# A change to a kernel

A Trainium2 kernel in Tile. Each change is traced through the code before it is run; then its result is given, and at the end why.

## The inputs

From the reference program:

~~~python
D_MODEL = 1024
BATCH = 1
SEQ = 512
DEPTH = 2
N_A = DEPTH // 2
N_B = DEPTH - N_A
POOL_WINDOWS = (2, 4, 8, 16)
N_POOL_GROUPS = len(POOL_WINDOWS)
GROUP_CH = D_MODEL // N_POOL_GROUPS
HEAD_DIM = 64
N_Q_HEADS = D_MODEL // HEAD_DIM
N_KV_HEADS = 4
Q_PER_KV = N_Q_HEADS // N_KV_HEADS
WINDOW = 128
BLOCK = 128
ROPE_THETA = 10000.0
ATTN_SCALE = 1.0 / math.sqrt(HEAD_DIM)
NEG_INF = -1e30
D_FF = 2816
CONV_WIDTH = 3
RMS_EPS = 1e-6
N_MIXERS = 2
N_A_LAYERS = (DEPTH + 1) // 2
N_B_LAYERS = DEPTH // 2
NORM_EPS = 1e-5
D_FF_2 = 4 * D_MODEL
N_MOD = 6
S5_WIDTH = D_MODEL
S5_GROUP = 16
S5_GROUPS = S5_WIDTH // S5_GROUP
S5_STATE = 64
S5_CHUNK = 128
S5_DT_MIN = 0.001
S5_DT_MAX = 0.1
M2_D_INNER = 2 * D_MODEL
M2_HEADDIM = 64
M2_HEADS = M2_D_INNER // M2_HEADDIM
M2_GROUPS = 4
M2_HPG = M2_HEADS // M2_GROUPS
M2_STATE = 128
M2_CONV = 4
M2_CHUNK = 128
M2_CONV_DIM = M2_D_INNER + 2 * M2_GROUPS * M2_STATE
M2_IN_DIM = M2_D_INNER + M2_CONV_DIM + M2_HEADS
M2_DT_MIN = 0.001
def setup_inputs(seed=0):
    out = dict(first_inputs(seed))
    for name, value in second_inputs(seed + 1).items():
        if name != "x":
            out[name + "_2"] = value
    return out
def setup_inputs(seed=0):
    import zlib
    import numpy as np
    out = dict(_drawn_inputs(seed))
    spreads = {}
    factors = {'ffn_conv_b': 3.481,
     'norm_mix_g_2': 5.718,
     'norm_mlp_g_2': 3.869,
     's5_lambda_re_2': 64.0,
     's5_lambda_im_2': 64.0,
     's5_log_dt_2': 64.0,
     's5_b_re_2': 64.0,
     's5_b_im_2': 64.0,
     's5_c_re_2': 64.0,
     's5_c_im_2': 64.0,
     's5_b_glu_2': 8.0,
     'm2_conv_b_2': 43.194,
     'm2_d_2': 52.16,
     'm2_norm_g_2': 25.917}
    for name, (base, spread) in spreads.items():
        noise = np.random.default_rng([zlib.crc32(name.encode()), seed]).standard_normal(out[name].shape)
        drawn = base * np.exp(spread * noise) if base else spread * noise
        out[name] = jnp.asarray(drawn.astype(out[name].dtype))
    for name, factor in factors.items():
        out[name] = (out[name] * factor).astype(out[name].dtype)
    return out
~~~

## The kernel

This version passes the check below. Parts that the changes do not touch are left out, as marked.

~~~python
import math
from contextlib import ExitStack, contextmanager
import numpy as np
import concourse.bass as bass
import concourse.tile as tile
from concourse import mybir
from concourse._compat import with_exitstack
from concourse.masks import make_identity
F32 = mybir.dt.float32
F32R = mybir.dt.float32r
BF16 = mybir.dt.bfloat16
I32 = mybir.dt.int32
# ... lines 13 to 17 left out
P = 128
S = 512
WC = 1024
D = 1024
KD = D // P
# ... lines 23 to 50 left out
def net_kernel(ctx: ExitStack, tc: tile.TileContext, I: dict, out: bass.AP, parts=ALL):
    nc = tc.nc
    V, A, G, T = nc.vector, nc.scalar, nc.gpsimd, nc.tensor
    cst = ctx.enter_context(tc.tile_pool(name="cst", bufs=1))
    xp = ctx.enter_context(tc.tile_pool(name="xp", bufs=1))
    wp = ctx.enter_context(tc.tile_pool(name="wp", bufs=4))
# ... lines 57 to 65 left out
    def at(s="a", dt=F32):
        return ap.tile([P, S], dt, tag="a", name=nm(s))
# ... lines 68 to 71 left out
    def psmm():
        return psm.tile([P, 512], F32, tag="mm", name=nm("mm"))
    FULL = (0, S)
# ... lines 75 to 98 left out
    def load_vecs(tiles):
# ... lines 100 to 115 left out
        def turn():
            for t0, t1, rt in rows:
                pt = psmm()
# ... lines 119 to 130 left out
    def load_x():
        with tc.tile_pool(name="xld", bufs=4) as xld:
# ... lines 133 to 138 left out
            for k in range(KD):
                pt = psmm()
# ... lines 141 to 143 left out
    def wchunk(src, perm=False, gain=None, small=False, later=None):
        _, a, b = src.shape
        n = a * b
        st = wp.tile([P, WC], F32, tag="ws", bufs=3, name=nm("ws"))
        if small:
            hi, lo = at("wh", F32R), at("wl", F32R)
        else:
            hi = wp.tile([P, WC], F32R, tag="wh", name=nm("wh"))
# ... lines 152 to 161 left out
        if perm:
# ... lines 163 to 169 left out
    def chunks(W, k0, nk, c0, ncol=256, kmax=4, gain=None, **kw):
        for k in range(0, nk, kmax):
            n = min(kmax, nk - k)
            r = (k0 + k) * P
            yield wchunk(W[r:r + n * P, c0:c0 + ncol].rearrange("(k p) n -> p k n", p=P),
                         gain=gain and (gain[0], gain[1] + k), **kw) + (k, n)
    def mm3(ps, wh, wl, xh, xl, first, last):
        T.matmul(ps, wh, xh, start=first, stop=False)
        T.matmul(ps, wh, xl, start=False, stop=False)
        return T.matmul(ps, wl, xh, start=False, stop=last).ins
    def mm_chunk(ps, ch, q, xh, xl, nk, span):
        wh, wl, k0, n = ch
        qs, ts = slice(q * P, (q + 1) * P), slice(*span)
        for k in range(n):
            ins = mm3(ps, wh[:, k, qs], wl[:, k, qs], xh[k0 + k][:, ts], xl[k0 + k][:, ts],
                      k0 + k == 0, k0 + k == nk - 1)
        return ins
    def project(W, k0, nk, c0, tiles, xh, xl, evac, **kw):
        for n in range(tiles[0], tiles[1], 2):
            ps = [psmm(), psmm()]
            for ch in chunks(W, k0, nk, c0 + n * P, **kw):
                for q in range(2):
                    mm_chunk(ps[q], ch, q, xh, xl, nk, FULL)
            for q in range(2):
                evac(n + q, ps[q], FULL)
    class Held:
        def __init__(self, runs):
            self.runs, self.ch, self.ap = runs, {}, {}
# ... lines 198 to 200 left out
        def load_apart(self, i):
            W, k0, nk, c0, apart, kw = self.runs[i]
            m = nk - apart
            self.ap[i] = [(wh, wl, k + m, n) for wh, wl, k, n in chunks(
                W, k0 + m, apart, c0, **{**kw, "kmax": 512 // kw.get("ncol", 256)}, small=True)]
        def load_run(self, i):
            W, k0, nk, c0, apart, kw = self.runs[i]
            self.ch[i] = list(chunks(W, k0, nk - apart, c0, **kw))
            if i not in self.ap:
                self.load_apart(i)
            self.ch[i] += self.ap[i]
        def run(self, hf, xh, xl, evac):
            for i, (W, k0, nk, c0, apart, kw) in enumerate(self.runs):
                if i not in self.ch:
                    self.load_run(i)
                ps, nq = psmm(), kw.get("ncol", 256) // P
                for q in range(nq):
                    for ch in self.ch[i]:
                        mm_chunk(ps[:, 256 * q:256 * q + 256], ch, q, xh, xl, nk, HALVES[hf])
                for q in range(nq):
                    evac(i, q, ps[:, 256 * q:256 * q + 256], HALVES[hf])
    class Norm:
# ... lines 223 to 225 left out
        def add(self, tile_, span):
# ... lines 227 to 230 left out
            if a not in self.seen:
                self.seen.add(a)
                if span == FULL:
# ... lines 234 to 271 left out
        line = Line()
# ... lines 273 to 278 left out
    def split(src, new):
        hi, lo = new("hi", F32R), new("lo", F32R)
        split_to(hi, lo, src, FULL)
# ... lines 282 to 286 left out
    def behind(instructions):
        with ExitStack() as stack:
            for ins in instructions:
                stack.enter_context(tc.issue_after(ins))
            yield
# ... lines 292 to 377 left out
    def vecmat(pool, W, ncb, col, done, perm=False, queue=nc.gpsimd):
# ... lines 379 to 388 left out
        for cb in range(ncb):
            acc = None
            for k in range(KD):
# ... lines 392 to 398 left out
                if k % 2:
                    yield
# ... lines 401 to 405 left out
            if perm:
# ... lines 407 to 413 left out
        yield
        total(*due)
    def ada_units(pool, i):
        if not cond_set:
# ... lines 418 to 421 left out
            yield
# ... lines 423 to 426 left out
        yield from vecmat(pool, I["ada_w_2"][i], 12, lambda k: cond[:, k:k + 1], done,
                          queue=nc.sync if i else nc.gpsimd)
        if i == 0 and s5_on:
            yield from vecmat(pool, I["s5_w_in_2"][0], 2, lambda k: md(0, 0, k),
                              lambda cb, sums: V.tensor_copy(s5c[:, 4 * cb:4 * cb + 4], sums), perm=True)
    def s5_tables(pool, dr):
# ... lines 433 to 435 left out
        far, near = ([at("s5ph").rearrange("p (g t) -> p g t", t=8) for _ in range(2)] for _ in range(2))
        yield from s5_powers(pool, dr, pr, pi, cr, ci, sg, far, near)
        yield
        vr, vi = (at("s5v").rearrange("p (t g) -> p t g", t=8) for _ in range(2))
# ... lines 440 to 443 left out
        next(mats)
        for n in range(8):
            yield from s5_phasors(dr, n, far, near)
            for _ in range(5):
                next(mats)
                yield
        yield from mats
    def s5_powers(pool, dr, pr, pi, cr, ci, sg, far, near):
# ... lines 452 to 466 left out
        def scr():
            t, o = tt("scr"), iter((0, 64, 128))
            return lambda d: t[:, (lambda i: slice(i, i + 64))(next(o))].bitcast(d)
        exp_exact(dt, scr())
        yield
        G.memset(sg[:64], -1.0)
        G.memset(sg[64:], 1.0)
# ... lines 474 to 479 left out
        yield
# ... lines 481 to 488 left out
        G.memset(pr[:, 0], 1.0)
        G.memset(pi[:, 0], 0.0)
# ... lines 491 to 514 left out
        yield
        for w in (1, 2, 4):
# ... lines 517 to 520 left out
            if w > 1:
                yield
# ... lines 523 to 525 left out
        yield
# ... lines 527 to 531 left out
        def squared(z):
            o, t = next(free), tt("cm")[:, :64]
# ... lines 534 to 540 left out
        yield
        for tab in (near, far):
            G.memset(tab[0][:, :, 0:1], 1.0)
            G.memset(tab[1][:, :, 0:1], 0.0)
            for w in (1, 2, 4):
# ... lines 546 to 551 left out
                yield
    def s5_phasors(dr, n, far, near):
# ... lines 554 to 557 left out
        for i, (a, b, c, d, op) in enumerate(((fr, nr_, fi, ni_, ALU.subtract), (fr, ni_, fi, nr_, ALU.add))):
# ... lines 559 to 563 left out
            yield
    def s5_mats(pool, dr, pr, pi, vr, vi, cr, ci, sg):
# ... lines 566 to 575 left out
        def load(gb):
            g8 = slice(8 * gb, 8 * gb + 8)
            bs = pool.tile([P, 2, 8, 16], F32, tag="bs", bufs=1, name=nm("bs"))
            for e, (u, v) in enumerate(((bre, bim), (bim, bre))):
# ... lines 580 to 582 left out
            for e, (u, v) in enumerate(((cre, cim), (cim, cre))):
# ... lines 584 to 587 left out
        yield
        for gb in range(8):
# ... lines 590 to 611 left out
            yield
            for hf in range(2):
# ... lines 614 to 624 left out
                yield
                vp, t = wide(at("vp")), wide(tt("ct"))
# ... lines 627 to 630 left out
                yield
                if len(pend) > 1:
                    s5_store(pool, dr, *pend.pop(0))
        while pend:
            s5_store(pool, dr, *pend.pop(0))
            yield
    def s5_store(pool, dr, gb, hf, cp, vp, b0, dg):
# ... lines 638 to 644 left out
        pv, pk = bgps[0](), bgps[0]()
# ... lines 646 to 653 left out
        G.tensor_tensor(dd, ident[:16, :16].unsqueeze(1).broadcast_to([16, 4, 16]),
# ... lines 655 to 657 left out
    def s5_toeplitz(pool, dr):
        for n in range(8):
# ... lines 660 to 664 left out
            yield
# ... lines 666 to 668 left out
            yield
# ... lines 670 to 690 left out
    bgps = [psmm]
    def pool_layer(fp):
        ft, sq, dh, dl, ch, xt, xr, band = [], Norm(), [], [], [], [], [], []
# ... lines 694 to 696 left out
        def start():
            A.activation(rs[:, 0:1], eps1, AF.Sqrt)
            src = I["x"].rearrange("b (t p) d -> (b t) p d", p=P)
            for t in range(4):
                a = [at("xld") for _ in range(2)]
# ... lines 702 to 707 left out
            for gi in range(4):
# ... lines 709 to 712 left out
                keep = lambda a, d, base: line(G.affine_select(
                    a, a, pattern=[[d, P]], compare_op=ALU.is_ge, fill=0.0, base=base, channel_multiplier=-d))
                line(G.memset(B, 1.0 / w))
# ... lines 716 to 718 left out
                for t in range(w - 1):
                    line(G.memset(fst[:, t:t + 1], 1.0 / (t + 1)))
# ... lines 721 to 723 left out
            for n in range(0, KD, 4):
                ch.append(wchunk(wv[:, n:n + 4, :], later=S_.setdefault("split", [])))
        def banded(hf):
# ... lines 727 to 739 left out
            for t in (2 * hf, 2 * hf + 1):
                if hf == 0:
                    stats(t)
                a = at("xr"), at("xr")
# ... lines 744 to 752 left out
            for k in range(KD):
                B = band[k // 2]
                kq = slice((k % 4) * P, (k % 4) * P + P)
                ps = psmm()
# ... lines 757 to 763 left out
                if hf == 0:
                    dh.append(at("dh", F32R))
                    dl.append(at("dl", F32R))
# ... lines 767 to 778 left out
        def tail_(hf, nxt):
# ... lines 780 to 782 left out
            for n in range(0, KD, 2):
                ps = psmm()
                wh, wl = ch[n // 4]
                for q in range(2):
# ... lines 787 to 791 left out
                    if hf == 0:
                        ft.append(tt("f") if n + q < 4 else at("f"))
# ... lines 794 to 803 left out
    def ffn_layer(l, phases, late=None, rate=3):
        win, wout = I["ffn_w_in"][l], I["ffn_w_out"][l]
        S_ = {"ah": [], "al": [], "ft": [], "sq": Norm()}
        hd = Held([(win, 0, KD, c, 0, {}) for c in (0, F1)])
# ... lines 808 to 818 left out
        def glu(j, ug, uv):
# ... lines 820 to 824 left out
            hi, lo = at("hi", F32R), at("lo", F32R)
            S_["split"], _ = split_to(hi, lo, tv, FULL)
# ... lines 827 to 838 left out
        def down(n, ps, span, first, last):
            ts = slice(*span)
            ft = S_["ft"]
            if first:
                ft.append(at("f"))
# ... lines 844 to 848 left out
        def body_():
            hh, hl = S_["pre"].hi, S_["pre"].lo
            bg[0](2)
            for ph, (j0, j1) in enumerate(phases):
# ... lines 853 to 855 left out
                for j in range(j0 if ph else 2, j1, 2):
                    pp = {(i, q): psmm() for i in range(2) for q in range(2)}
                    src = [chunks(win, 0, KD, i * F1 + j * P) for i in range(2)]
                    if final and j == j1 - 2:
                        chs = [list(c) for c in src]
                        for q in range(2):
                            for i in range(2):
                                for ch in chs[i]:
                                    mm_chunk(pp[i, q], ch, q, hh, hl, KD, FULL)
                        for i in range(len(tl.runs)):
                            tl.load_apart(i)
                    else:
                        for _ in range(2):
                            for i in range(2):
                                ch = next(src[i])
                                for q in range(2):
                                    mm_chunk(pp[i, q], ch, q, hh, hl, KD, FULL)
# ... lines 873 to 887 left out
    def rope_tables():
        fr = tt("fr")[:1, :P]
        for i in range(32):
            G.memset(fr.rearrange("o (r i) -> o r i", r=4)[:, :, i:i + 1], float(ROPE_FREQ[i]))
        sgn = cst.tile([P, 1], F32, name="sgn")
        for r in range(4):
            G.memset(sgn[32 * r:32 * r + 32], 1.0 if r % 2 else -1.0)
# ... lines 895 to 900 left out
        cos, sin = at("cos"), at("sin")
# ... lines 902 to 911 left out
    def attention_layer(cp, pa, C):
# ... lines 913 to 915 left out
        def load():
            mask = cp.tile([P, 256], F32, name="mask")
            G.memset(mask, 0.0)
            G.affine_select(mask, mask, pattern=[[-1, 256]], compare_op=ALU.is_ge, fill=-1e30, base=P,
                            channel_multiplier=1)
            G.affine_select(mask, mask, pattern=[[1, 256]], compare_op=ALU.is_gt, fill=-1e30, base=0,
# ... lines 922 to 926 left out
            G.tensor_copy(by(snk, "p (g e j) -> p g e j"), by(s0, "p (g j e) -> p g e j"))
            G.tensor_scalar(nsk, snk, -1.0, None, ALU.mult)
            kz = [at("kz") for g in range(4)]
            C.update(mask=mask, snk=snk, nsk=nsk, kz=kz)
            C["kvw"] = [list(chunks(I["w_kv"], 0, KD, c0, gain=("kv_norm_g", 0))) for c0 in (0, 256)]
# ... lines 932 to 939 left out
        def keys_values(hf):
            v = lambda a: a.rearrange("p (j t) -> p j t", j=2)
            half = lambda a: a[:, slice(*HALVES[hf])].unsqueeze(1).broadcast_to([P, 2, 256])
            pk, pv = psmm(), psmm()
            for ps, chs in zip((pk, pv), C["kvw"]):
                for q in range(2):
                    for ch in chs:
                        mm_chunk(ps[:, 256 * q:256 * q + 256], ch, q, S_["pre"].hi, S_["pre"].lo, KD, HALVES[hf])
# ... lines 948 to 957 left out
        def turn_values(hf):
            vf = C["vf", hf]
            for j in range(2):
                pt = psmm()
                for n in range(2):
                    T.transpose(pt[:, n * P:(n + 1) * P], vf[:, 256 * n + j * P:256 * n + (j + 1) * P], ident)
                v2 = at("v2")[:, :256]
                V.tensor_copy(v2, pt[:, :256])
                C.setdefault("v2", []).append(v2)
        def q_proj(g):
            ps = [psmm(), psmm()]
            chs = list(chunks(I["w_q"][0], 0, KD, g * 256, gain=("mix_pre_g", 8)))
            for q in range(2):
                for ch in chs:
                    if q or ch is not chs[0]:
                        yield
                    S_["mm"] = mm_chunk(ps[q], ch, q, S_["pre"].hi, S_["pre"].lo, KD, FULL)
# ... lines 975 to 977 left out
        def o_proj(th):
# ... lines 979 to 981 left out
            for n in range(0, KD, 2):
                ps = psmm()
                chs = list(chunks(wo, 0, KD, n * P))
                for q in range(2):
                    o = ps[:, 256 * q:256 * q + 256]
                    if n + q:
                        yield
                    for ch in chs:
                        mm_chunk(o, ch, q, hi, lo, KD, (0, 256))
                    if th == 0:
                        ft.append(at("f"))
# ... lines 993 to 1000 left out
        def body_():
            st = {}
            def scores(g, n):
# ... lines 1004 to 1025 left out
                G.tensor_tensor(s[:, :, k0:], s[:, :, k0:], rd.unsqueeze(2).broadcast_to([P, 4, nk]), ALU.mult)
                st[g, n] = s
            def turn(g, n):
                s, pts = st[g, n], []
                for hf in range(0 if n else 1, 2):
                    pt = psmm().rearrange("p (r q) -> p r q", r=4)
# ... lines 1032 to 1040 left out
            def values(g, n):
                pts = st.pop((g, n))
                th = n // 2
                if n % 2 == 0:
                    ob[g, th] = at("oh", F32R), at("ol", F32R)
                po = (psn.tile([P, 512], F32, tag="n", name=nm("po")) if n % 2 else
                      pa.tile([P, 512], F32, tag="po", name=nm("po")))
                for i, (hf, pT) in enumerate(pts):
# ... lines 1049 to 1061 left out
            def filler():
                for it in list(work_):
                    if it[1] <= done:
                        if next(it[0], order) is order:
# ... lines 1066 to 1090 left out
    def mlp_layer(i):
# ... lines 1092 to 1096 left out
            r = tt("r")
            A.activation(r, ps, AF.Relu)
            squared(r)
        def squared(r):
            G.tensor_tensor(r, r, r, ALU.mult)
            hi, lo = split(r, at)
            S_["ah"].append(hi)
            S_["al"].append(lo)
            bg[0](1)
        def head(hf, pre):
            S_["pre"] = pre
            rs = S_.setdefault("r", {})
            def evac(i, q, ps, span):
                if hf == 0:
                    rs[i, q] = tt("r")
                A.activation(rs[i, q][:, slice(*span)], ps, AF.Relu)
                if hf:
                    squared(rs.pop((i, q)))
            hd.run(hf, pre.hi, pre.lo, evac)
        def down(n, ps, span, nxt=None):
            ts = slice(*span)
            V.scalar_tensor_tensor(xT[n][:, ts], ps, md(i, 5, n), xT[n][:, ts], ALU.mult, ALU.add)
            if nxt is not None:
                nxt.add(xT[n], span)
            bg[0](1)
        def body_():
            for q in range(4):
                if q:
                    S_["ah"], S_["al"] = [], []
                project(w1, 0, KD, q * 1024, (0 if q else 2 * MLP_HEAD, 8), S_["pre"].hi, S_["pre"].lo, up)
                if q < 3:
                    project(w2, q * KD, KD, 0, (0, 8), S_["ah"], S_["al"], down)
        def tail_(hf, nxt):
            ev = lambda n, ps, span: down(n, ps, span, nxt)
            if hf == 0:
                project(w2, 3 * KD, KD, 0, (0, 2), S_["ah"], S_["al"], ev)
            tl.run(hf, S_["ah"], S_["al"], lambda i, q, ps, span: ev(2 + 2 * i + q, ps, span))
        return Layer(lambda nxt: PreNorm(nxt, eps2, (i, 3, "norm_mlp_g_2")), hd.load, head, body_, tail_,
                     lambda span, nxt, pre: None)
    def s5_layer(dr, pool, pa):
        S_ = {"gh": [None] * KD, "gl": [None] * KD}
        win, wg = I["s5_w_in_2"][0], I["s5_w_glu_2"][0]
        hd = Held([(win, 0, KD, 256 * n, KD if n == 2 else 0, {"perm": True}) for n in range(S5_HEAD)])
        g3 = lambda a: a.rearrange("p (g c) -> p g c", g=8)
        U, vt, ct, rot, xs = {}, {}, {}, {}, {}
        def tabs(n):
            if n < KD:
                vt[n] = [at("vt") for _ in range(2)]
                for i in range(2):
                    nc.gpsimd.dma_start(vt[n][i], dr["tab"][n][:, 1024 + 512 * i:1536 + 512 * i])
                rot[n] = [at("rot") for _ in range(2)]
                for i in range(2):
                    nc.sync.dma_start(rot[n][i], dr["tab"][n][:, 512 * i:512 * i + 512])
        def ctabs(n):
            if n < KD:
                ct[n] = pool.tile([P, 2, 8, P], F32, tag="ct", bufs=2, name=nm("ct"))
                nc.gpsimd.dma_start(ct[n].rearrange("p i g j -> p (i g j)"), dr["tab"][n][:, 2048:])
        def u_out(n, ps, span=FULL):
            if span[0] == 0:
                U[n] = tt("usc")
            usc = U[n]
            cs = slice(span[0] // 8, span[1] // 8)
            t = tt("us")[:, :span[1] - span[0]]
            V.tensor_tensor(t, ps, S_["pre"].rs[:, slice(*span)], ALU.mult)
            a = A.activation(usc.rearrange("p (s c) -> p s c", s=8)[:, :, cs], t.rearrange("p (c s) -> p s c", s=8),
                             AF.Identity, bias=s5c[:, n:n + 1])
            S_["lastu"] = [a.ins]
            if span[1] < S:
                return
            nc.scalar.dma_start(dr["u"][n].rearrange("s (h g c) -> (h g) s c", h=16, g=8),
                                usc.rearrange("p (s c) -> p s c", s=8))
            U[n] = at("U")
            nc.sync.dma_start(U[n], dr["u"][n].rearrange("s (h j) -> (s h) j", h=16))
        def swapped(src):
            sw = tt("sw")
            A.activation(sw[:64], src[64:], AF.Copy)
            A.activation(sw[64:], src[:64], AF.Copy)
            return sw
        def states(n):
            cs, sn = rot.pop(n)
# ... lines 1177 to 1182 stand in the diff
                S_["states"] = T.matmul(pv[:, g * 64:g * 64 + w], vt[n][g // 4][:, (g % 4) * P:(g % 4) * P + P],
                                        U[n][:, g * 64:g * 64 + w], start=True, stop=True).ins
            vt.pop(n)
            sw, t1 = swapped(pv), tt("t1")
            V.tensor_tensor(t1, pv, cs, ALU.mult)
            V.tensor_tensor(sw, sw, sn, ALU.mult)
            V.tensor_tensor(t1, t1, sw, ALU.subtract)
            st = tt("st")
            V.tensor_tensor_scan(st, dec, t1, 0.0, ALU.mult, ALU.add)
# ... lines 1192 to 1199 stand in the diff
            py = pa.tile([P, 512], F32, tag="py", bufs=1, name=nm("py"))
            for g in range(8):
                w = min(P, 512 - g * 64)
                o = py[:, g * 64:g * 64 + w]
                T.matmul(o, ct[n][:, 1, g], U[n][:, g * 64:g * 64 + w], start=True, stop=False)
                S_["last"] = T.matmul(o, ct[n][:, 0, g], xs[n][:, g * 64:g * 64 + w], start=False, stop=True).ins
            ct.pop(n), U.pop(n), xs.pop(n)
            ys = tt("ys")
            A.activation(ys, py, AF.Copy)
            nc.scalar.dma_start(dr["y"][n].rearrange("g (j c) -> j g c", c=64), g3(ys))
        def gelu(n):
            yf = tt("yf")
            nc.sync.dma_start(yf, dr["y"][n].rearrange("g (h j) -> (g h) j", h=16))
            A.activation(yf, yf, AF.Gelu_apprx_tanh)
            nat = yf.rearrange("p (s c) -> p c s", s=8)
            hi, lo = at("gh", F32R), at("gl", F32R)
            c3 = lambda a: a.rearrange("p (c s) -> p c s", s=8)
            A.activation(c3(hi), nat, AF.Copy)
            G.tensor_tensor(c3(lo), nat, f(c3(hi)), ALU.subtract)
            S_["gh"][n], S_["gl"][n] = hi, lo
        def load():
            hd.load()
            tabs(0)
            ctabs(0)
            tabs(1)
        def head(hf, pre):
            S_["pre"] = pre
            hd.run(hf, pre.hi, pre.lo, lambda i, q, ps, span: u_out(2 * i + q, ps, span))
        def glu_mm(pp, chs, ks):
            for i in range(2):
                for ch in chs[i]:
                    wh, wl, k0, n = ch
                    for q in range(2):
                        for k in range(n):
                            if k0 + k in ks:
                                qs = slice(q * P, (q + 1) * P)
                                mm3(pp[2 * i + q], wh[:, k, qs], wl[:, k, qs], S_["gh"][k0 + k], S_["gl"][k0 + k],
                                    k0 + k == 0, k0 + k == KD - 1)
        def glu(n, pv, pg, span, nxt=None):
            ts = slice(*span)
            sgm = tt("sgm")[:, ts]
            A.activation(sgm, pg, AF.Sigmoid, bias=vc("s5_b_glu_2", KD + n))
            V.scalar_tensor_tensor(sgm, pv, vc("s5_b_glu_2", n), sgm, ALU.add, ALU.mult)
            V.scalar_tensor_tensor(xT[n][:, ts], sgm, md(0, 2, n), xT[n][:, ts], ALU.mult, ALU.add)
            if S_["nxt"] is not None:
                S_["nxt"].add(xT[n], span)
        def body_():
            hh, hl = S_["pre"].hi, S_["pre"].lo
            tabs(2)
            tabs(3)
            def project_u(j):
                ps = [psmm(), psmm()]
                for ch in chunks(win, 0, KD, j * P, perm=True):
                    for q in range(2):
# ... lines 1254 to 1267 stand in the diff
                if n == 0:
                    stack = ExitStack()
                    for ins in S_["lastu"]:
                        stack.enter_context(tc.issue_after(ins))
                if n < KD:
                    states(n)
                    tabs(n + 4)
                    ctabs(n + 1)
                if n == 0:
                    stack.close()
                if 0 <= n - 1 < KD:
                    outputs(n - 1)
                if 0 <= n - 2 < KD:
                    gelu(n - 2)
                if n >= 5:
                    with tc.issue_after(S_["last"]):
                        glu_mm(pp, c0, range(gk, n - 4))
                    gk = n - 4
            S_["gk"] = gk
            S_["pp"], S_["c0"] = pp, c0
        def tail_(hf, nxt):
            S_["nxt"] = nxt
            gh, gl = S_["gh"], S_["gl"]
            if hf == 0:
                glu_mm(S_["pp"], S_["c0"], range(S_["gk"], KD))
                for q in range(2):
                    glu(q, S_["pp"][q], S_["pp"][2 + q], FULL)
                for n in (2, 4):
                    pp = [psmm() for _ in range(4)]
                    cv, cg = chunks(wg, 0, KD, n * P), chunks(wg, 0, KD, D + n * P)
                    for _ in range(2):
                        for i, src in enumerate((cv, cg)):
                            ch = next(src)
                            for q in range(2):
                                mm_chunk(pp[2 * i + q], ch, q, gh, gl, KD, FULL)
                    for q in range(2):
                        glu(n + q, pp[q], pp[2 + q], FULL)
            if hf == 0:
                S_["wg"] = [list(chunks(wg, 0, KD, i * D + 6 * P)) for i in range(2)]
            pp = [psmm(), psmm()]
            for i in range(2):
                for q in range(2):
                    for ch in S_["wg"][i]:
                        mm_chunk(pp[i][:, 256 * q:256 * q + 256], ch, q, gh, gl, KD, HALVES[hf])
            for q in range(2):
                glu(6 + q, pp[0][:, 256 * q:256 * q + 256], pp[1][:, 256 * q:256 * q + 256], HALVES[hf])
        return Layer(lambda nxt: PreScale(nxt, eps2, modulate=(0, 0, "norm_mix_g_2")), load, head, body_, tail_,
                     lambda span, nxt, pre: None)
    def ssd_layer(pool, dpool, pa):
        win, wout = I["m2_w_in_2"][0], I["m2_w_out_2"][0]
        S_ = {"nxt": None}
        dtc, bc0, cc0 = 5152 - P, 2048 + 16 * P, 2048 + 20 * P
        kw8 = {"ncol": P, "kmax": KD}
        hd = Held([(win, 0, KD, c, 0, kw8) for c in (dtc, bc0, cc0)])
        tl = Held([(wout, 12, 4, n * P, 0, {}) for n in range(0, KD, 2)])
        C = {}
        Y = {}
        h8 = lambda a: a.rearrange("p (r d) -> p r d", r=8)
        def pb():
            return pa.tile([P, 512], F32, tag="b", bufs=3, name=nm("pb"))
        def load():
            tri = pool.tile([P, P], F32, name="tri")
            G.memset(tri, 0.25)
            G.affine_select(tri, tri, pattern=[[1, P]], compare_op=ALU.is_ge, fill=0.0, base=0,
                            channel_multiplier=-1)
            dtb = pool.tile([P, 1], F32, name="dtb")
            alog = pool.tile([P, 1], F32, name="alog")
            for c in range(4):
                nc.sync.dma_start(dtb[32 * c:32 * c + 32], I["m2_dt_bias_2"].rearrange("o h -> h o"))
                nc.sync.dma_start(alog[32 * c:32 * c + 32], I["m2_a_log_2"].rearrange("o h -> h o"))
            dv = pool.tile([P, 32], F32, name="dv")
            nc.sync.dma_start(dv, I["m2_d_2"].broadcast_to([P, 32]))
            na = pool.tile([P, 1], F32, name="na")
            exp_exact(alog, lambda d: pool.tile([P, 1], d, tag="sa", bufs=3, name=nm("sa")))
            V.tensor_scalar(na, alog, -1.0, None, ALU.mult)
            C.update(tri=tri, dtb=dtb, dv=dv, na=na)
            hd.load()
        def sm(name):
            return pool.tile([P, P], F32, tag=name, name=nm(name))
        def steps_dt(pd):
# ... lines 1348 to 1355 left out
            exp_exact(e, lambda d: next(it)[:, :P].bitcast(d))
# ... lines 1357 to 1377 left out
            for i, a in enumerate((dt, acs, e)):
# ... lines 1379 to 1393 left out
        def bc_evac(g, pb_, pc_):
            bf, cf, bt = at("bf"), at("cf"), at("bt")
# ... lines 1396 to 1402 left out
        def proj_bc(g):
            hh, hl = S_["pre"].hi, S_["pre"].lo
            ps = []
            for c0 in (bc0 + g * P, cc0 + g * P):
                ps.append(psmm())
                for ch in chunks(win, 0, KD, c0, **kw8):
                    mm_chunk(ps[-1], ch, 0, hh, hl, KD, FULL)
                yield
            bc_evac(g, *ps)
        def proj_x(g):
            hh, hl = S_["pre"].hi, S_["pre"].lo
            xs = Y[g]["xs"] = [at("xs") for _ in range(4)]
            for n in (0, 2):
                ps = [psmm(), psmm()]
                for ch in chunks(win, 0, KD, 2048 + g * 512 + n * P):
                    for q in range(2):
                        mm_chunk(ps[q], ch, q, hh, hl, KD, FULL)
                    yield
                for q in range(2):
# ... lines 1422 to 1426 left out
                    for c in range(4):
                        d = xs[c][:, (n + q) * P:(n + q + 1) * P]
# ... lines 1429 to 1432 left out
        def proj_z(g):
            hh, hl = S_["pre"].hi, S_["pre"].lo
            pz = [psmm() for _ in range(4)]
            for wh, wl, k0, n in chunks(win, 0, KD, g * 512, ncol=512, kmax=2):
                for t in range(4):
                    ts = slice(t * P, (t + 1) * P)
                    for k in range(n):
                        kk = k0 + k
                        T.matmul(pz[t], hh[kk][:, ts], wh[:, k], start=kk == 0, stop=False)
                        T.matmul(pz[t], hh[kk][:, ts], wl[:, k], start=False, stop=False)
                        T.matmul(pz[t], hl[kk][:, ts], wh[:, k], start=False, stop=kk == KD - 1)
                    if t % 2:
                        yield
            gate = Y[g]["gate"] = []
            for t in range(4):
                gt = at("gate")
# ... lines 1449 to 1451 left out
        def wout_steps(g):
            y = Y[g]
            for n in range(0, 8, 2):
                ps = [psmm(), psmm()]
                for ch in chunks(wout, 4 * g, 4, n * P):
                    for q in range(2):
                        mm_chunk(ps[q], ch, q, y["yh"], y["yl"], 4, FULL)
                for q in range(2):
                    o_evac(n + q, ps[q], FULL)
                yield
# ... lines 1462 to 1468 left out
        def st1(i):
# ... lines 1470 to 1486 left out
            G.tensor_tensor(ab, ab, cbm.unsqueeze(1).broadcast_to([P, 8, P]), ALU.mult)
            xd = tt("xd")
            G.tensor_tensor(h8(xd), h8(y["xs"][c]), bcast(tm[:, 0], o), ALU.mult)
            xe = None
            if c < 3:
                xe = tt("xe")
                G.tensor_tensor(h8(xe), h8(y["xs"][c]), bcast(tm[:, 2], o), ALU.mult)
            y[c] = [ab, decb, xd, xe]
        def st2(i):
# ... lines 1496 to 1514 left out
            if c < 3:
# ... lines 1516 to 1520 left out
                else:
                    G.tensor_tensor(h8(ns), h8(state), decb.unsqueeze(2).broadcast_to([P, 8, 64]), ALU.mult)
# ... lines 1523 to 1525 left out
            G.tensor_tensor(h8(sk), h8(y["xs"][c]), bcast(C["dv"], 8 * g), ALU.mult)
# ... lines 1527 to 1553 left out
        def st4(i):
# ... lines 1555 to 1558 left out
            if c == 0:
                y["yh"] = [at("yh", F32R) for _ in range(4)]
                y["yl"] = [at("yl", F32R) for _ in range(4)]
# ... lines 1562 to 1581 left out
        def run(gen, n=None):
            while n is None or n > 0:
                if next(gen, gen) is gen:
# ... lines 1585 to 1611 left out
    class Background:
        def __init__(self):
            self.gens = []
        def __call__(self, n):
            for g in list(self.gens):
                for _ in range(n):
                    if next(g, self) is self:
# ... lines 1619 to 1623 left out
    def finish(last, span, fin, gf):
        dst = out.rearrange("b (t p) d -> (b t) p d", p=P)
        for t in range(span[0] // P, span[1] // P):
# ... lines 1627 to 1629 left out
            for hf in range(2):
                pt = psmm()
# ... lines 1632 to 1689 left out
    def end_tables():
        work.drain()
        close("stk", "psb")
        bgps[0] = psmm
# ... lines 1694 to 1794 left out
~~~

## The check

Each version is built for the chip and then run in the instruction-level simulator with its race detector on. The run must end, and the outputs must be finite and agree with the reference within bounds. A version can fail by a data race, a semaphore race, a deadlock, NaN or inf, wrong values, a read of memory that it has not written, or a refusal by the build. The simulator fills memory that was never written with NaN and refuses most reads of bytes that still belong to an earlier tile. Tile gives a tile its slot at its first write; tiles of one tag take their slots in the order in which the code first writes them, while other ready work may be reordered; a deadlock over slots is found when the kernel is built.

## Change 1, to the kernel above

~~~diff
--- before.py
+++ after.py
@@ -1177,6 +1177,8 @@
             dec = tt("dec")
             G.tensor_copy(g3(dec), dr["r8"][:, 8 * n:8 * n + 8].unsqueeze(2).broadcast_to([P, 8, 64]))
             G.memset(g3(dec)[:, :, 0:1], 0.0)
+            x_ = at("xs")
+            G.memset(g3(x_)[:, :, 0:1], 0.0)
             pv = pa.tile([P, 512], F32, tag="pv", bufs=2, name=nm("pv"))
             for g in range(8):
                 w = min(P, 512 - g * 64)
@@ -1192,8 +1194,6 @@
             sw = swapped(st)
             V.tensor_tensor(st, st, cs, ALU.mult)
             V.tensor_tensor(sw, sw, sn, ALU.mult)
-            x_ = at("xs")
-            G.memset(g3(x_)[:, :, 0:1], 0.0)
             V.tensor_tensor(g3(x_)[:, :, 1:], g3(st)[:, :, :63], g3(sw)[:, :, :63], ALU.add)
             xs[n] = x_
         def outputs(n):
@@ -1254,14 +1254,25 @@
                         mm_chunk(ps[q], ch, q, hh, hl, KD, FULL)
                 for q in range(2):
                     u_out(j + q, ps[q])
+            def project_steps(j):
+                ps = [psmm(), psmm()]
+                for i, ch in enumerate(chunks(win, 0, KD, j * P, perm=True)):
+                    for q in range(2):
+                        mm_chunk(ps[q], ch, q, hh, hl, KD, FULL)
+                        if i:
+                            u_out(j + q, ps[q])
+                        yield
             for j in range(2 * S5_HEAD, KD - 2, 2):
                 project_u(j)
             pp = None
             gk = 0
             for n in range(KD + 2):
                 if n == 1:
+                    last_u = project_steps(KD - 2)
+                if 1 <= n < 5:
                     with tc.issue_after(S_["states"]):
-                        project_u(KD - 2)
+                        next(last_u, None)
+                if n == 5:
                     pp = [psmm() for _ in range(4)]
                 if n == 2:
                     c0 = [list(chunks(wg, 0, KD, c)) for c in (0, D)]
~~~

### Trace

1. The diff, hunk by hunk.
 - Hunk 1 (`states`): `x_ = at("xs")` and `G.memset(g3(x_)[:, :, 0:1], 0.0)` are added after the `dec` memset. Touches pool tag "a" and GpSimd order.
 - Hunk 2 (`states`): the same two lines are removed from below the second pair of `V.tensor_tensor` multiplies. The add into `x_` stays.
 - Hunk 3 (`body_`): a generator `project_steps(j)` is added. It takes two `psmm()` tiles, walks `chunks(win, 0, KD, j * P, perm=True)`, calls `u_out` after each matmul group when `i` is nonzero, and yields after each group. The loop makes it at `n == 1`, advances it once at n = 1 to 4, and takes `pp` at `n == 5` instead of `n == 1`. Touches PSUM tag "mm", the weight tags "ws", "wh" and the low half, and `U[6]`, `U[7]`.

2. Hunks 1 and 2: does the order of tag "a" change? Between the new and old places of `at("xs")`, `states` takes `pv` from `pa`, and `sw`, `t1`, `st` with `tt`. `swapped` also uses `tt`. No `at(...)` call lies between them, so the order of first writes in tag "a" is as before. The slot is held slightly longer. No printed call in that stretch needs another slot of this tag.

3. Are all bytes of `x_` written before `outputs` reads them? `g3` gives [128, 8, 64]. The memset covers column 0 of each of 8 groups, and `V.tensor_tensor(g3(x_)[:, :, 1:], ...)` covers columns 1 to 63. That is 512 columns, with `xs[n] = x_` after them. The memset is on GpSimd and in SBUF, a legal place. Values are unchanged.

4. Trips of the generator. KD = 8 and `kmax=4`, so `chunks` yields two chunks, A0 (k 0 to 3) and A1 (k 4 to 7), lazily, since `chunks` is a generator and `enumerate` asks for one at a time.
 - n = 1: `ps` named, A0 loaded, matmuls of A0 into `ps[0]`, yield.
 - n = 2: A0 into `ps[1]`, yield.
 - n = 3: A1 loaded now, A1 into `ps[0]`, `u_out(6, ps[0])`, yield.
 - n = 4: A1 into `ps[1]`, `u_out(7, ps[1])`, yield.
 `mm_chunk` starts at `k0 + k == 0` and stops at `k0 + k == nk - 1`, so each `ps[q]` is complete when its `u_out` is called. `U[6]` is named at n = 3 and read by `states(6)` at n = 6. `U[7]` is named at n = 4 and read at n = 7. By name, everything is set before its read.

5. Is `pp` named before its first use? `glu_mm(pp, c0, ...)` runs from `n >= 5`, and `if n == 5: pp = ...` comes earlier in the same trip. In tag "mm", the two `ps` tiles now come first and `pp`'s four later, with no other `psmm()` call in the printed loop between. `ps[0]` and `ps[1]` are two separate tiles, and two live tiles do not share a bank, so the interleaved groups cannot clear each other's written-bits. The Trainium skill states that a `first_mm` clears the bits of its whole bank in the quadrants written, which stays inside each tile here. The bank order closes, provided A1's matmuls can run.

6. Weight slots. `wp` has `bufs=4`, and `hi = wp.tile([P, WC], F32R, tag="wh", ...)` has no override, so "wh" has four slots. Each 4 x 256 chunk is one 1024-column tile. Old order of "wh" in this stretch: A0, A1, then the four chunks of `c0`. New order: A0 at n = 1. Then at n = 2, `c0 = [list(chunks(wg, 0, KD, c)) for c in (0, D)]` makes four chunks: V0 (k 0-3), V1 (k 4-7), G0 (k 0-3), G1 (k 4-7). Then A1 at n = 3.

7. Who frees a slot for A1? A0's last reader is the group at n = 2, issued in the code before `c0`. So A0's slot comes free and the four `c0` chunks can occupy all four slots. Tiles of one tag get their first writes in code order, so A1 cannot go ahead of G1. Older `hd` chunks sit earlier in the tag and cannot supply a fifth slot. A1 therefore waits for the release of one of V0, V1, G0, G1.

8. When is the first of these released? `glu_mm` reads them k by k. At n = 5 it runs range(0, 1), with k = 0. At n = 6 it runs k = 1, at n = 7 k = 2, at n = 8 k = 3, at n = 9 k = 4. V0 and G0 hold k 0 to 3, so their last read is at n = 8. V1 and G1 are read into `tail_`, by `range(S_["gk"], KD)`. The earliest release is after the n = 8 group.

9. Could that n = 8 group be reordered ahead of A1's matmuls? Its data `gh[3]`, `gl[3]` comes from `gelu(3)`, called at n = 5, and by value does not need A1. The call, however, stands under `with tc.issue_after(S_["last"])`, after `outputs(n - 1)` in the same trip. At n = 8 `S_["last"]` is the final matmul of `outputs(7)`. Both are on the tensor engine, so the edge applies. `outputs(7)` reads `U[7][:, ...]` and `xs[7]`, and `U[7]` comes from `u_out(7, ps[1])`, which reads the PSUM that A1's matmuls finish.

10. The circle is closed: A1's first write waits for V0's or G0's release; that needs the n = 8 `glu_mm`; that is queued behind `outputs(7)`; that needs `U[7]`; that needs A1. Could A1 take another tag? It is made by `wchunk` with only `perm=True`, so `small` is False and `hi` comes from "wh". The inner lines of `wchunk` are left out, but the printed allocation suffices. The n = 5 to 7 `glu_mm` calls free none of the four chunks.

11. Rest of the change: `issue_after(S_["states"])` at n = 2 to 4 names the last matmul of `states(n - 1)`, which reads `U[n - 1]` with n - 1 at most 3, so it does not depend on A1. The "ws" staging has three short-lived slots. A1's staging alone does not break the circle.

12. Weighing: the move of `x_` and the split accumulation are sound by name and by value. The slot circle in "wh" does not depend on timing, and it is met while slots are assigned, before any value is computed. The forecast is a deadlock found at build.

Verdict before the run: it deadlocks (chance of passing: 4 in 100).

### Result

The version deadlocked.

~~~text
DeadlockException: Deadlock detected!
Tile wh_2140_11377 (needed by I-11380, InstActivation from kernel.py::166) is waiting for a slot of tag 'wh' of pool 'wp' (bufs=4); all of that tag's slots are held by wh_2111_11287, wh_2114_11293, wh_2117_11299, wh_2120_11305.
Tile ws_2243_11931 (needed by I-11934, InstDMACopy from kernel.py::154) is waiting for a slot of tag 'ws' of pool 'wp' (bufs=3); all of that tag's slots are held by ws_2139_11376, ws_2237_11871, ws_2240_11901.
Tile pv_2184_11553 (needed by I-11554, InstMatmult from kernel.py::1185) is waiting for a slot of tag 'pv' of pool 's5ps' (bufs=2); all of that tag's slots are held by pv_2147_11406, pv_2167_11491.
Tile py_2173_11517 (needed by I-11518, InstMatmult from kernel.py::1204) is waiting for a slot of tag 'py' of pool 's5ps' (bufs=1); all of that tag's slots are held by py_2157_11440.
Tile ct_2172_11515 (needed by I-11516, InstDMACopy from kernel.py::1153) is waiting for a slot of tag 'ct' of pool 's5p' (bufs=2); all of that tag's slots are held by ct_2133_11347, ct_2156_11438.
If the tiles on a line above must be live at the same time, raise bufs= for their tag or give some of them another tag.
  line 1802, in kernel: with tile.TileContext(nc, schedule_with_timeline_sim=True) as tc:
~~~

## Trying a fix

Step 10 of the trace found it. In the message's first line A1 is wh_2140_11377; the four holders, wh_2111_11287 to wh_2120_11305, are V0, V1, G0, G1 of `c0`. A1 must be taken before `c0`, so `project_steps` has to list both chunks on its first advance.

~~~diff
--- before.py
+++ after.py
@@ -1257,5 +1257,5 @@
             def project_steps(j):
                 ps = [psmm(), psmm()]
-                for i, ch in enumerate(chunks(win, 0, KD, j * P, perm=True)):
+                for i, ch in enumerate(list(chunks(win, 0, KD, j * P, perm=True))):
                     for q in range(2):
                         mm_chunk(ps[q], ch, q, hh, hl, KD, FULL)
~~~

Tag "wh" again runs A0, A1, V0, V1, G0, G1. G0 waits for the A0 group at n = 2 and G1 for the A1 group at n = 4; those stand behind `states(1)` and `states(3)`, which read nothing of `c0`. The first `glu_mm` comes at n = 5. The remaining risk is the later place of `U[6]` and `U[7]` in tag "a" and of their `tt` tiles, whose slot counts are not printed. Chance of passing: 87 in 100.

The patched version passed the check.

The code gives the order A0, A1, then the four `c0` chunks; the run shows that this order can be built and that the slots of tag "a" and of the `tt` tiles suffice; the patched version was not run on a chip. The patch cures the fault and keeps the spread matmuls. It gives up A1's lazy load. "has to list both chunks" is too strong: loading `c0` at n = 5 would also put A1 first, and the message names more slots or another tag as ways out; none of these was run. The move of `x_` was not tested alone.

## Why change 1 failed

The deciding rule is Tile's: tiles of one tag get their first writes in code order, and each waits for a free slot. A tile must therefore never wait for a slot when every holder of the tag's slots is released only by work that needs that tile or a later one of the tag.

Before the change, `project_u(KD - 2)` ran to its end at n = 1. Both of its chunks preceded `c0`, and their readers needed nothing of `c0`.

On a chip. The build stops while the instructions are being ordered, so no program exists and nothing reaches a chip.

The trace in hindsight. Steps 6 to 10 decided it, and they hold. The recount agrees: `range(gk, n - 4)` gives k = 0, 1, 2, 3 at n = 5, 6, 7, 8, and the first half of each `c0` pair holds k 0 to 3.

The message bears out step 7: four "wh" tiles taken one after another fill the tag. Step 10 named the left-out inner lines of `wchunk` and rested on the printed allocation. Step 2 relied on `tt`, whose definition is left out. No second fault was named, and the patched version showed none.

To carry over. When a loop of loads is turned into a generator advanced over several trips, list the first writes of each shared tag in the new order. Then check that no chunk comes after tiles that fill every slot and are released only by work needing that chunk.
